# Two-layer transformer trunk: mixed attention and seven-product block-matrix squared-ReLU feed-forward

A Trainium2 kernel in Tile, and a series of changes to it. Each change is traced through the code, then its result is given.

Each of two layers runs attention over two kinds of heads and then a feed-forward part in four groups; both feed-forward products use seven block forms ("11", "x3" and so on), the first one from group 1 on. _Weights.next hands out weight units in the order of _UNITS, each split into float32r high and low parts, and callbacks registered with then mostly refill or sum the raw buffers after a unit's split. TensorE takes three matmuls per weight product into PSUM banks tagged "mm", "s", "t" and "o". The activations go to sides, with chunks of x, or in group 0 two of the spots, as scratch, and gather adds finished banks, scaled by r2, into the y tiles. Tile derives the ordering from the tiles' reads and writes in code order.

## The inputs

The reference program's inputs, by name, type and shape:

~~~text
x: float32 [1, 512, 1024]
w_in: float32 [2, 1024, 3072]
w_o: float32 [2, 1024, 1024]
attn_norm: float32 [2, 1024]
subln_norm: float32 [2, 128]
lam_q1: float32 [2, 64]
lam_k1: float32 [2, 64]
lam_q2: float32 [2, 64]
lam_k2: float32 [2, 64]
mlp_norm: float32 [2, 1024]
w_ff1: float32 [2, 1024, 4096]
w_ff2: float32 [2, 4096, 1024]
final_norm: float32 [1024]
~~~

## The kernel

This version passes the check below. Parts that the changes do not touch are left out, as marked.

~~~python
import math
from contextlib import ExitStack
import concourse.bass as bass
import concourse.tile as tile
from concourse import mybir
from concourse.masks import make_identity
from concourse._compat import with_exitstack
F32 = mybir.dt.float32
F32R = mybir.dt.float32r
BF16 = mybir.dt.bfloat16
AF = mybir.ActivationFunctionType
ALU = mybir.AluOpType
AX = mybir.AxisListType
PSUM = bass.MemoryType.PSUM
P = 128
S = 512
D = 1024
L = 2
FF = 4096
KC = D // P
FC = FF // P
GROUPS = 4
GP = FC // GROUPS // 2
EPS = 1e-6
SCALE = 0.125
NEG = -1.0e30
MMC = 0.000422
ORDER = ("d0", "w0", "d1", "d2", "d3", "w2", "s0", "u0", "s1", "s2", "s3", "u2")
LAG2, LAG3, KSB = 2, 3, 8
MTB = 1
TB = 6
WARM = 8
RA, RB = (24, 26), (32, 31)
MAN = ()
_CTX = {}
DLY_R, DLY_D, DLY_S, DLY_Q = 3.5, 10.2, 9.0, 6.0
TAIL, ATT, DENSE, CAP = 6.0, 53.0, 145.0, 0.1
FORMS = ("11", "x3", "x2", "21", "x1", "x4", "22")
FORMS2 = ("11", "x3", "21", "x2", "x1", "x4", "22")
SIDE = {"11": 0, "x4": 1, "21": 2, "x1": 3, "x3": 4, "x2": 5, "22": 6}
HOME = {"11": 0, "x1": 0, "x3": 1, "x2": 1, "x4": 1, "22": 2, "21": 2}
CHAIN = {"11": "X", "x2": "X", "x1": "X", "22": "X", "x3": "V", "x4": "V", "21": "Y"}
SUMS = {"11": (1, 0), "x3": (0, 1), "x2": (0, 0), "21": (1, 0), "x1": (0, 1), "x4": (0, 0), "22": (1, 1)}
QUADS = ("11", "12", "22", "21")
SBQ, SBK, SBV, DFQ, DFK, DFV = (i * 512 for i in range(6))
def _unit_list():
    units = []
    def qk(l, cq, ck, b):
        units.append(("p", l, cq + b * P))
        units.append(("p", l, ck + b * P))
    for l in range(L):
        for item in ORDER:
            b = int(item[1])
            if item[0] == "d":
                units.append(("x", l, b, 0))
                units.append(("x", l, b, 1))
            elif item[0] == "s":
                qk(l, SBQ, SBK, b)
            else:
                for half in range(2):
                    units.append(("v", l, (SBV if item[0] == "u" else DFV) + b * P, half))
        for half in (1, 0):
            for j in range(4):
                units.append(("o", l, half, j))
        for g in range(GROUPS):
            if g == 0:
                units.extend(("1", l, f) for f in range(2 * GP))
            else:
                units.extend(("s", l, g, j, form) for j in range(2) for form in FORMS)
            for form in FORMS2:
                for c in range(GP // 2):
                    units.append(("f", l, g, form, c))
    return units
_UNITS = _unit_list()
_INDEX = {u: i for i, u in enumerate(_UNITS)}
_RING = [i for i, u in enumerate(_UNITS) if u[0] not in "fs"]
_SLOT = {u: n for n, u in enumerate(_RING)}
_QUAD = [(l, g, q, c) for l in range(L) for g in range(GROUPS) for c in range(GP // 2) for q in QUADS]
_FIRST = [(l, g, j, q) for l in range(L) for g in range(1, GROUPS) for j in range(2) for q in QUADS]
class _Weights:
    def __init__(self, nc, dram, rawp, splp):
        self.nc, self.dram, self.rawp = nc, dram, rawp
        self.loaded = self.split = self.used = self.turn = 0
        self.raw, self.tiles, self.home, self.then = {}, {}, {}, {}
        self.depth = 3
        self.limit = len(_RING) // L
        self.eager = False
        self.pools = [splp]
        self.owner = {}
        self.rest_of = {}
    def load(self, n):
        while self.loaded < min(n, self.limit):
            i = _RING[self.loaded]
            t = self.rawp.tile([P, 1024], F32, tag="raw", name=f"raw{i}")
            self.nc.sync.dma_start(t, self.dram[self.loaded])
            self.raw[i] = t
            self.loaded += 1
    def round(self, o, src):
        if self.eager:
            return self.nc.vector.tensor_copy(o, src)
        return self.nc.scalar.activation(o, src, AF.Copy)
    def split_part(self, i, a, b):
# ... lines 103 to 105 left out
        if i not in self.tiles:
# ... lines 107 to 109 left out
            hi = self.pools[k // 2].tile([P, 1024], F32R, tag="whi", name=f"whi{i}")
            lo = self.pools[k // 2].tile([P, 1024], F32R, tag="wlo", name=f"wlo{i}")
# ... lines 112 to 117 left out
    def spot(self, i):
        n = 2 * len(self.pools) if _UNITS[i][0] in "1fs" else 2
        return self.turn % n if self.turn < n else 0
    def do_split(self, n, ahead=None):
        while self.split < min(n, len(_UNITS)):
# ... lines 123 to 133 left out
            for fn in self.then.pop(i, ()):
                fn()
    def next(self, kind, alone=False):
        i = self.used
        assert _UNITS[i][0] in kind
        self.used += 1
        if i > 0 and not alone:
            self.do_split(i + 2 * len(self.pools), i)
        return self.tiles.pop(i)
@with_exitstack
def trunk(ctx, tc, opened, xT, w, w2, w1, gfin, lamv, cos, sin, out):
    nc = tc.nc
    cp = ctx.enter_context(tc.tile_pool(name="cp", bufs=1))
    wraw = ctx.enter_context(tc.tile_pool(name="wraw", bufs=3))
    wspl = ctx.enter_context(tc.tile_pool(name="wspl", bufs=2))
    ps = ctx.enter_context(tc.tile_pool(name="ps", bufs=2, space=PSUM))
    dp = ctx.enter_context(tc.tile_pool(name="dp", bufs=1, space=bass.MemoryType.DRAM))
# ... lines 151 to 153 left out
    def bank(tag, name):
        if tag == "any":
            tag = ("mm", "s", "s", "mm", "s")[turn[0] % 5]
            turn[0] += 1
        ring[0] += tag == "s"
        return ps.tile([P, 512], F32, tag=tag, name=name, bufs=banks[tag])
    if MAN:
        ctx.enter_context(tc.manual_schedule(engines={getattr(mybir.EngineType, e) for e in MAN}))
    W = _Weights(nc, w, wraw, wspl)
    cp.tile([P, 32], F32, tag="lead", name="lead")
    begin = cp.tile([P, 192], F32, tag="begin", name="begin")
    g_all, W.first = begin[:, 0:64], begin[:, 64:192]
    x = cp.tile([P, KC, S], F32, tag="x", name="x")
    h_hi = cp.tile([P, KC, S], F32R, tag="h_hi", name="h_hi")
    h_lo = cp.tile([P, KC, S], F32R, tag="h_lo", name="h_lo")
    norms = cp.tile([P, 2, S], F32, tag="norms", name="norms")
    ssq, rbc = norms[:, 0, :], norms[:, 1, :]
    waves = cp.tile([P, 2, S], F32, tag="waves", name="waves")
    cos_t, sin_t = waves[:, 0, :], waves[:, 1, :]
    edge = cp.tile([P, S], F32, tag="edge", name="edge")
    ident = edge[:, 384:512]
    lam_sm = cp.tile([P, L, 2], F32, tag="lamsm", name="lam_sm")
    lam_ex = cp.tile([P, L, 2], F32, tag="lamex", name="lam_ex")
    raws = [wraw.tile([P, 1024], F32, tag="raw", name=f"raw{i}") for i in range(2)]
# ... lines 178 to 188 left out
    mhalf = cp.tile([P, 4], F32, tag="mhalf", name="mhalf")
    nc.vector.memset(mhalf, -0.5)
    nc.gpsimd.memset(edge[:, 0:384], 0.0)
    prime = cp.tile([P, 1], F32, tag="prime", name="prime")
# ... lines 193 to 197 left out
    def gcol(which, l, c):
        i = {"attn": l * 8, "mlp": 16 + l * 8, "final": 32, "sub": 40 + l}[which] + c
        return g_all[:, i : i + 1]
    nlam = cp.tile([P, L], F32, tag="nlam", name="nlam")
    gsub = cp.tile([P, L], F32, tag="gsub", name="gsub")
    rcol = cp.tile([P, 4], F32, tag="rcol", name="rcol")
    ms = cp.tile([P, 4], F32, tag="ms", name="ms")
    mean = cp.tile([P, 4], F32, tag="mean", name="mean")
    r2 = cp.tile([P, 4], F32, tag="r2", name="r2")
    fin = cp.tile([P, 24], F32, tag="fin", name="fin")
    cp.tile([P, 24], F32, tag="trail", name="trail")
    def split(hi, lo, src):
        a = nc.scalar.activation(hi, src, AF.Copy)
        nc.vector.tensor_tensor(out=lo, in0=src, in1=hi.bitcast(F32), op=ALU.subtract)
        return a
    def split_less(hi, lo, src):
        a = nc.scalar.activation(hi, src, AF.Copy, scale=-1.0)
        nc.vector.scalar_tensor_tensor(
            out=lo, in0=src, scalar=-1.0, in1=hi.bitcast(F32), op0=ALU.mult, op1=ALU.subtract)
        return a
    def make_h(c, g):
        a = nc.scalar.activation(h_hi[:, c, :], x[:, c, :], AF.Copy, scale=g)
        return a, nc.vector.scalar_tensor_tensor(
            out=h_lo[:, c, :], in0=x[:, c, :], scalar=g, in1=h_hi[:, c, :].bitcast(F32),
            op0=ALU.mult, op1=ALU.subtract)
    def add_sq(c, first, sqt, eng=nc.gpsimd):
        if first:
            return nc.scalar.activation(ssq, x[:, c, :], AF.Square), None
        sq = sqt("sq")
        s = nc.scalar.activation(sq, x[:, c, :], AF.Square)
        return s, eng.tensor_tensor(out=ssq, in0=ssq, in1=sq, op=ALU.add)
    def behind(a, b):
        tc.add_manual_dep(a.ins, b.ins.name, mybir.DependencyInfo(
            mybir.DependencyClass.NoSync, mybir.DependencyReason.DATA), reason="order")
# ... lines 232 to 245 left out
    def rms_square(src, name):
        pt = bank("t", "rs_" + name)
        for j in range(4):
            nc.tensor.transpose(pt[:, j * P : (j + 1) * P], src[:, j * P : (j + 1) * P], ident)
        nc.vector.tensor_reduce(out=mean, in_=pt.rearrange("p (j f) -> p j f", j=4), axis=AX.X, op=ALU.add)
        nc.vector.tensor_scalar(out=mean, in0=mean, scalar1=1.0 / D, scalar2=EPS, op0=ALU.mult, op1=ALU.add)
        nc.vector.reciprocal(r2, mean)
    def rms_b(bc, name, col, tag="t"):
        pt = bank(tag, "rb_" + name)
        for j in range(4):
            nc.tensor.transpose(pt[:, j * P : (j + 1) * P], col[:, j : j + 1].to_broadcast([P, P]), ident)
        nc.scalar.copy(bc, pt)
    def three(pt, a, b, first, last, goes_on=False):
        ah, al = a
        bh, bl = b
        nc.tensor.matmul(pt, ah, bh, start=first, stop=False, skip_group_check=goes_on)
        nc.tensor.matmul(pt, ah, bl, start=False, stop=False, skip_group_check=goes_on)
        nc.tensor.matmul(pt, al, bh, start=False, stop=last, skip_group_check=goes_on)
    def hpair(c):
        return h_hi[:, c, :], h_lo[:, c, :]
    def wpair(u, c, n=P):
        return u[0][:, c * n : (c + 1) * n], u[1][:, c * n : (c + 1) * n]
    def block(name, tag="mm"):
        pt = bank(tag, name)
        u = W.next("px" if name[0] == "p" else "1")
        for c in range(KC):
            three(pt, wpair(u, c), hpair(c), c == 0, c == KC - 1)
            yield pt if c == KC - 1 else None
    def constants(a2):
        nc.sync.dma_start(cos_t, cos)
        nc.sync.dma_start(sin_t, sin)
        lam_in = a2.tile([P, L * 4 * 64], F32, tag="t", name="lam_in", bufs=TB)
        nc.sync.dma_start(lam_in, lamv.partition_broadcast(P))
        lam4 = lam_in.rearrange("p (l j d) -> p l j d", l=L, j=4)
        lam_pr = a2.tile([P, L, 2, 128], F32, tag="t", name="lam_pr", bufs=TB)[:, :, :, 0:64]
# ... lines 281 to 291 left out
    for l in range(L):
        with ExitStack() as actx:
            am = actx.enter_context(tc.tile_pool(name=f"am{l}", bufs=1))
            ap_ = actx.enter_context(tc.tile_pool(name=f"at{l}", bufs=1))
            a2 = actx.enter_context(tc.tile_pool(name=f"a2{l}", bufs=2))
            a3 = actx.enter_context(tc.tile_pool(name=f"a3{l}", bufs=2))
            md_hi = am.tile([P, 4, S], F32R, tag="mdh", name=f"mdh{l}")
            md_lo = ap_.tile([P, 4, S], F32R, tag="mdl", name=f"mdl{l}")
            vs = ap_.tile([P, 4, 8, P], F32R, tag="vs", name=f"vs{l}")
            vd_hi = ap_.tile([P, 4, 512], F32R, tag="vdh", name=f"vdh{l}")
            vd_lo = ap_.tile([P, 4, 512], F32R, tag="vdl", name=f"vdl{l}")
            ms_hi, ms_lo = vd_hi, vd_lo
            xh, xl = (ap_.tile([P, 896], F32R, tag=f"x{n}", name=f"x{n}{l}") for n in "hl")
            zh, zl = (ap_.tile([P, 512], F32R, tag=f"z{n}", name=f"z{n}{l}") for n in "hl")
            nc.gpsimd.memset(zh[:, 0:128].bitcast(F32), 0.0)
            nc.gpsimd.memset(zl[:, 0:128].bitcast(F32), 0.0)
            def tt(name):
                return a2.tile([P, S], F32, tag="t", name=name, bufs=TB)
            def parts(name):
                return a2.tile([P, 2, 2, S], F32R, tag="hl", name=name)
# ... lines 312 to 402 left out
            def defer(delay, fn):
                later.append((clock[0] + delay, fn))
                later.sort(key=lambda e: e[0])
            def stack_tiles(kind, b, which):
                nm = f"{l}{kind}{b}{which}"
                out = [a2.tile([P, 2, S], F32R, tag="st" + which, name="st" + nm)]
                if which == "k":
                    out.append(a2.tile([P, 2, S], F32R, tag="kl", name="kl" + nm))
                stacks[(kind, b, which)] = out
                return out
            def move(dst, src):
                nc.sync.dma_start(dst.bitcast(F32), src.bitcast(F32))
# ... lines 415 to 471 left out
            def s1_sb(u):
# ... lines 473 to 475 left out
                for i in (2 * half, 2 * half + 1):
# ... lines 477 to 480 left out
                    keep = a2.tile([P, S], F32, tag="ks", name="keep" + nm, bufs=KSB)
                    sig = a2.tile([P, S], F32, tag="ks", name="sig" + nm, bufs=KSB)
                    C = a3.tile([P, S + 1], F32, tag="C", name="C" + nm)
# ... lines 484 to 492 left out
            def s1_df(u):
# ... lines 494 to 496 left out
                if half == 0:
                    tops[b] = a3.tile([P, 4], F32, tag="top", name=f"top{l}{b}", bufs=3)
                top = tops[b]
                for i in (2 * half, 2 * half + 1):
                    wd = P * (i + 1)
                    nm = f"{l}d{b}{i}"
                    sm = a3.tile([P, 5], F32, tag="sm", name="sm" + nm, bufs=4)
# ... lines 504 to 506 left out
                    for m in range(2):
                        pt = bank("s", f"S{nm}{m}") if both is None else both[:, 256 * m : 256 * m + 256]
                        scores(pt, st, m, i)
                        p = a2.tile([P, S], F32, tag="ks", name=f"p{nm}{m}", bufs=KSB)
# ... lines 511 to 539 left out
            def table(fn, last):
                a = nc.scalar.activation(prime, mhalf[:, 0:1], fn)
                behind(a, last)
# ... lines 543 to 560 left out
            def s3(u, parts_):
# ... lines 562 to 584 left out
                if half == 1:
                    o = heads.pop(key)
                    if kind == "s":
                        if m == 0:
                            heads[("mt", b)] = a2.tile([P, S], F32, tag="mt", name=f"mt{l}{b}", bufs=MTB)
# ... lines 590 to 595 left out
                    else:
                        os_ = a2.tile([P, S], F32, tag="mt", name=f"os{l}{b}", bufs=MTB)
# ... lines 598 to 600 left out
                        rc = a3.tile([P, 4], F32, tag="rc", name=f"rc{l}{b}")
# ... lines 602 to 613 left out
            def ok(key):
                return ready.get(key, 1e9) <= clock[0]
            late = []
            def start_norm():
                b, os_, sqo, rc = late[0]
                floor = a3.tile([P, 4], F32, tag="floor", name=f"floor{l}{b}")
                nc.vector.scalar_tensor_tensor(
                    out=floor, in0=tops[b], scalar=EPS, in1=tops[b], op0=ALU.mult, op1=ALU.mult)
                rms_a(sqo, 1.0 / P, rc, f"d{l}{b}", floor)
                return 0.43
            def finish():
                b, os_, _, rc = late.pop(0)
                rb = tt(f"rb{l}{b}")
                rms_b(rb, f"d{l}{b}", rc, "s")
                nc.gpsimd.tensor_mul(os_, os_, rb)
                split(md_hi[:, b, :], md_lo[:, b, :], os_)
                return 0.43
# ... lines 631 to 642 left out
            def values(u, parts_):
                while not ok(("v" + u["kind"], u["b"])):
                    yield 0
                yield from s3(u, parts_)
# ... lines 647 to 705 left out
                def walk(name, kind, b, which):
                    tag = "s" if step in (16, 32) else "mm"
                    if kind in "wu":
                        for _ in values_of(kind, b, ("s", "s") if step == 16 else ("mm", "mm")):
                            yield None
                    else:
                        yield from block(name, tag)
# ... lines 713 to 759 left out
        with ExitStack() as fctx:
            fe = fctx.enter_context(tc.tile_pool(name=f"fe{l}", bufs=1))
            fp = fctx.enter_context(tc.tile_pool(name=f"ff{l}", bufs=1))
            f2 = fctx.enter_context(tc.tile_pool(name=f"f2{l}", bufs=2))
            last = l == L - 1
            y = {q: (fe if q == (0, 0) else fp).tile([P, 2, 512], F32, tag=f"y{q[0]}{q[1]}", name=f"y{q[0]}{q[1]}_{l}")
                 for q in ((0, 0), (1, 0), (0, 1), (1, 1))}
            def quad(g, q, c):
                return w2[((l * GROUPS + g) * GP // 2 + c) * len(QUADS) + QUADS.index(q)]
            kept = {(k, c): fp.tile([P, 1024], F32, tag=f"q{k}{c}", name=f"q{k}{c}_{l}")
                    for k in range(3) for c in range(GP // 2) if (k, c) != (2, 1)}
            kept[(2, 1)] = waves.rearrange("p a t -> p (a t)")
            sides = [[fp.tile([P, 7, 2, 256], F32R, tag=f"A{n}{j}", name=f"A{n}{j}_{l}") for n in "hl"] for j in range(2)]
            hx = [fp.tile([P, 3, 4, 256], F32R, tag=f"hx{n}", name=f"hx{n}_{l}") for n in "hl"]
            def fetch(g, form, c):
                t = W.raw[_INDEX[("f", l, g, form, c)]] = kept[(HOME[form], c)]
                nc.sync.dma_start(t, quad(g, "12" if form == "x3" else form, c))
                if form == "x3":
                    nc.gpsimd.dma_start(t, quad(g, "22", c), accum_op=ALU.add)
            def grow(g, form, q, c):
                t = W.raw[_INDEX[("f", l, g, form, c)]] = kept[(HOME[form], c)]
                if q == form:
                    nc.sync.dma_start(t, quad(g, q, c))
                else:
                    nc.gpsimd.dma_start(t, quad(g, q, c), accum_op=ALU.add)
            def on_chip(g, c):
                t = W.raw[_INDEX[("f", l, g, "x4", c)]] = kept[(1, c)]
                nc.vector.tensor_tensor(out=t, in0=t, in1=kept[(2, c)], op=ALU.add)
            def then(unit, fn, *args):
                W.then.setdefault(_INDEX[unit], []).append(lambda: fn(*args))
            groups = [(g, j) for g in range(1, GROUPS) for j in range(2)]
            spots = {"d": kept[(2, 1)], "e": norms.rearrange("p a t -> p (a t)")}
            serves = {"a": ("11", "x2"), "b": ("x1",), "c": ("22",), "d": ("21", "x4"), "e": ("x3",)}
            def bring(n, role):
                if n == len(groups):
                    return
                if role not in spots:
                    spots[role] = wraw.tile([P, 1024], F32, tag="raw", name=f"first_{role}{l}")
                g, j = groups[n]
                quads = {"a": ("11",), "b": ("12",), "c": ("22",), "d": ("21",), "e": ("12", "22")}[role]
                for q in quads:
                    at = w1[_FIRST.index((l, g, j, q))]
                    if q == quads[0]:
                        nc.sync.dma_start(spots[role], at)
                    else:
                        nc.gpsimd.dma_start(spots[role], at, accum_op=ALU.add)
                for form in serves[role]:
                    W.raw[_INDEX[("s", l, g, j, form)]] = spots[role]
            def add(to, by):
                nc.vector.tensor_tensor(out=spots[to], in0=spots[to], in1=spots[by], op=ALU.add)
            def skip():
                W.turn = (W.turn + 1) % 4
            def let_load():
                W.limit += len(_RING) // L if not last else 0
                W.load(W.loaded + W.depth)
            for k in (1, 2):
                then(("1", l, k), skip)
            for k, role in ((5, "a"), (6, "b"), (7, "c")):
                then(("1", l, k), bring, 0, role)
            then(("f", l, 0, "x2", 1), bring, 0, "e")
            for n, (g, j) in enumerate(groups):
                then(("s", l, g, j, "x3"), add, "b", "a")
                then(("s", l, g, j, "x3"), add, "a", "e")
                then(("s", l, g, j, "x3"), bring, n + 1, "e")
                then(("s", l, g, j, "21"), add, "d", "a")
                then(("s", l, g, j, "21"), bring, n + 1, "a")
                then(("s", l, g, j, "x1"), bring, n + 1, "b")
                then(("s", l, g, j, "22"), bring, n + 1, "c")
                if j == 0:
                    then(("f", l, g - 1, "22", 1), bring, n, "d")
                    then(("s", l, g, j, "x4"), bring, n + 1, "d")
                else:
                    then(("s", l, g, j, "x4"), fetch, g, "21", 1)
            then(("s", l, GROUPS - 1, 1, "22"), let_load)
            if not last:
                then(("f", l, GROUPS - 1, "22", 1), nc.sync.dma_start, cos_t, cos)
                then(("f", l, GROUPS - 1, "22", 1), nc.sync.dma_start, sin_t, sin)
            for g in range(GROUPS):
                for c in range(GP // 2):
                    then(("f", l, g, "11", c), grow, g, "x1", "12", c)
                    then(("f", l, g, "x3", c), grow, g, "x2", "11", c)
                    then(("f", l, g, "x2", c), on_chip, g, c)
                    then(("f", l, g, "x2", c), grow, g, "22", "22", c)
                    if g + 1 < GROUPS:
                        then(("f", l, g, "x1", c), fetch, g + 1, "11", c)
                        then(("f", l, g, "x4", c), fetch, g + 1, "x3", c)
                        if c == 0:
                            then(("f", l, g, "22", c), fetch, g + 1, "21", c)
            for c in range(GP // 2):
                fetch(0, "11", c)
            W.pools.append(f2)
            if not last:
                park = dp.tile([KC, P, S], F32, tag="park", name="park")
                for c in range(KC):
                    nc.sync.dma_start(park[c], x[:, c, :])
            def tt2(out, a, b, op):
                return nc.vector.tensor_tensor(out=out, in0=a, in1=b, op=op)
            def evict_whole(pt, k):
                pair, which = k // 2, k % 2
                F = spots["de"[pair % 2]].rearrange("p (a t) -> p a t", a=4)
                hi, lo = (e[:, :, pair % 2, :] for e in sides[pair // 2])
                t = F[:, 2 * which : 2 * which + 2, :].rearrange("p a t -> p (a t)")
                nc.scalar.activation(t, pt, AF.Relu)
                nc.scalar.activation(t, t, AF.Square)
                if which == 0:
                    split(hi[:, 0, :], lo[:, 0, :], F[:, 1, :])
                    return
                split(hi[:, 1:3, :], lo[:, 1:3, :], F[:, 2:4, :])
                tt2(F[:, 1, :], F[:, 1, :], F[:, 0, :], ALU.subtract)
                tt2(F[:, 0, :], F[:, 2, :], F[:, 0, :], ALU.subtract)
                tt2(F[:, 2, :], F[:, 2, :], F[:, 1, :], ALU.add)
                tt2(F[:, 3, :], F[:, 2, :], F[:, 3, :], ALU.subtract)
                split(hi[:, 3:5, :], lo[:, 3:5, :], F[:, 0:2, :])
                split_less(hi[:, 5, :], lo[:, 5, :], F[:, 2, :])
                split(hi[:, 6, :], lo[:, 6, :], F[:, 3, :])
            ta, tb_, tc_ = (kept[k].rearrange("p (a t) -> p a t", a=4) for k in ((1, 0), (1, 1), (2, 0)))
            early, late_ = slice(0, 256), slice(256, 512)
            h_forms = {"11": [e[:, 0:4, late_] for e in (h_hi, h_lo)], "x4": [e[:, 4:8, early] for e in (h_hi, h_lo)],
                       "21": [e[:, 4:8, late_] for e in (h_hi, h_lo)], "x1": [e[:, 0:4, early] for e in (h_hi, h_lo)],
                       "x3": [e[:, 0] for e in hx], "x2": [e[:, 1] for e in hx], "22": [e[:, 2] for e in hx]}
            def scaled(out, c0, half, other, op):
                for c in range(4):
                    nc.vector.scalar_tensor_tensor(
                        out=out[:, c, :], in0=x[:, c0 + c, half], scalar=gcol("mlp", l, c0 + c), in1=other[:, c, :],
                        op0=ALU.mult, op1=op)
            def h_form(k):
                if k == 1:
                    for c in range(4):
                        nc.scalar.activation(ta[:, c, :], x[:, c, early], AF.Copy, scale=gcol("mlp", l, c))
                    scaled(tb_, 0, late_, ta, ALU.subtract)
                elif k == 2:
                    scaled(tc_, 4, early, ta, ALU.subtract)
                    split(*h_forms["x3"], tb_)
                elif k == 3:
                    scaled(ta, 0, late_, tc_, ALU.add)
                elif k == 4:
                    scaled(tb_, 4, late_, ta, ALU.subtract)
                    split_less(*h_forms["x2"], ta)
                elif k == 5:
                    split_less(*h_forms["22"], tb_)
                elif k == 6:
                    for c in range(GP // 2):
                        fetch(0, "x3", c)
                elif k == 7:
                    split(*h_forms["x1"], tc_)
                    for c in range(GP // 2):
                        fetch(0, "21", c)
            def temp(k, name):
                if k == 3:
                    return bank("o", name)
                while ring[0] % 3 != k:
                    bank("s", "skip")
                return bank("s", name)
            def chunk(j, k):
                return x[:, ((4, 5, 6, 7), (4, 5, 0, 1))[j][k], :]
            def quad_group(g, j, banks_):
                nm = f"{l}{g}{j}"
                X, V, Y = (temp(k, f"{n}{nm}") for k, n in zip(banks_, "XVY"))
                sx, v3 = x[:, 2, :], x[:, 3, :]
                F = [chunk(j, k) for k in range(4)]
                both = x[:, 4:8, :].rearrange("p (a b) t -> p a b t", b=2)[:, :, 0, :]
                if j:
                    both = x.rearrange("p (a b) t -> p a b t", b=4)[:, :, 0, :]
                hi, lo = ([e[:, k, :, :].rearrange("p a t -> p (a t)") for k in range(7)] for e in sides[j])
                for form in FORMS:
                    u = W.next("s")
                    to = {"x3": V, "x4": V, "21": Y}.get(form, X)
                    h = h_forms[form]
                    for pr in range(2):
                        for c in range(4):
                            at = 512 * pr + P * c
                            three(to[:, 256 * pr : 256 * pr + 256], (u[0][:, at : at + P], u[1][:, at : at + P]),
                                  (h[0][:, c, :], h[1][:, c, :]),
                                  form in ("11", "x3") and pr == c == 0, pr == 1 and c == 3, True)
                    if form == "11":
                        nc.scalar.copy(Y, X)
                    elif form == "x3":
                        nc.scalar.copy(v3, V)
                    elif form == "x2":
                        nc.scalar.copy(sx, X)
                    elif form == "21":
                        nc.scalar.activation(F[1], Y, AF.Relu)
                        nc.scalar.activation(F[1], F[1], AF.Square)
                        split(hi[0], lo[0], F[1])
                    elif form == "x1":
                        nc.vector.scalar_tensor_tensor(
                            out=F[2], in0=X, scalar=-1.0, in1=v3, op0=ALU.mult, op1=ALU.subtract)
                    elif form == "x4":
                        tt2(F[0], V, sx, ALU.add)
                        nc.scalar.activation(both, both, AF.Relu)
                        nc.scalar.activation(both, both, AF.Square)
                        split(hi[1], lo[1], F[2])
                        tt2(F[1], F[1], F[0], ALU.subtract)
                        tt2(F[0], F[2], F[0], ALU.subtract)
                        tt2(F[2], F[2], F[1], ALU.add)
                        split(sides[j][0][:, 3:5, :, :].rearrange("p k a t -> p (k a t)"),
                              sides[j][1][:, 3:5, :, :].rearrange("p k a t -> p (k a t)"),
                              x[:, 4:6, :].rearrange("p c t -> p (c t)"))
                    else:
                        nc.scalar.activation(F[3], X, AF.Relu, scale=-1.0)
                        nc.scalar.activation(F[3], F[3], AF.Square)
                    if j and form in ("11", "x3", "x2"):
                        rest_of_forms(0, {"11": "21", "x3": "x2", "x2": "22"}[form])
            def rest_of_forms(j, form):
                F = [chunk(j, k) for k in range(4)]
                hi, lo = ([e[:, k, :, :].rearrange("p a t -> p (a t)") for k in range(7)] for e in sides[j])
                if form == "21":
                    split(hi[2], lo[2], F[3])
                elif form == "x2":
                    split_less(hi[5], lo[5], F[2])
                elif form == "22":
                    tt2(F[3], F[2], F[3], ALU.subtract)
                    split(hi[6], lo[6], F[3])
            fresh = set() if last else set(y)
            def place(tb, j):
                return y[(tb // 2, j)][:, tb % 2, :]
            def gather(quad, banks_, rs=(0, 1)):
                steps = []
                for r in rs:
                    tb = 2 * quad[0] + r
                    o, by = place(tb, quad[1]), r2[:, tb : tb + 1]
                    if quad in fresh:
                        steps.append(nc.scalar.activation(o, banks_[r], AF.Copy, scale=by))
                    else:
                        steps.append(nc.vector.scalar_tensor_tensor(
                            out=o, in0=banks_[r], scalar=by, in1=o, op0=ALU.mult, op1=ALU.add))
                if 1 in rs:
                    fresh.discard(quad)
                return steps
            def forth(tb, j):
                pt = bank("t", f"xT{tb}{j}")
                for k in range(4):
                    nc.tensor.transpose(pt[:, k * P : (k + 1) * P], x[:, 4 * j + k, tb * P : (tb + 1) * P], ident)
                nc.scalar.activation(place(tb, j), pt, AF.Copy, scale=-1.0 if j else 1.0)
            columns, rests = {}, []
            def back(c):
                pt = bank("t", f"yT{l}{c}")
                for tb in range(4):
                    nc.tensor.transpose(pt[:, tb * P : (tb + 1) * P], place(tb, c // 4)[:, c % 4 * P : (c % 4 + 1) * P], ident)
                columns[c] = nc.vector.tensor_tensor(
                    out=x[:, c, :], in0=x[:, c, :], in1=pt, op=ALU.add if c < 4 else ALU.subtract)
                return make_h(c, gcol("attn", l + 1, c))
            def square(tb, j):
                return nc.scalar.activation(
                    ft(f"junk{tb}{j}"), place(tb, j), AF.Square, accum_out=fin[:, 4 * tb + 4 + j : 4 * tb + 5 + j])
            def last_row(banks_):
                half = [place(3, 1)[:, 0:256], banks_[1][:, 0:256]]
                m = [fin[:, n : n + 1] for n in (16, 17, 18, 19, 0)]
                by = r2[:, 3:4]
                add = nc.vector.scalar_tensor_tensor(
                    out=half[0], in0=banks_[0][:, 0:256], scalar=by, in1=half[0], op0=ALU.mult, op1=ALU.add)
                ends = [nc.scalar.activation(
                    ft(f"junk3{n}")[:, 0:256], half[n], AF.Square, scale=by if n else 1.0,
                    accum_out=m[4] if n else m[1]) for n in range(2)]
                part = nc.vector.tensor_scalar(
                    out=m[2], in0=m[0], scalar1=m[1], scalar2=D * EPS, op0=ALU.add, op1=ALU.add)
                whole = nc.vector.tensor_tensor(out=m[4], in0=m[4], in1=m[2], op=ALU.add)
                nc.gpsimd.tensor_tensor(out=m[3], in0=m[4], in1=mhalf[:, 0:1], op=ALU.pow)
                return add, ends, part, whole
            def store_last(bank_):
                o = place(3, 1)
                done = store(3, 0, True)
                for n in range(2):
                    cols = slice(256 * n, 256 * n + 256)
                    nc.vector.scalar_tensor_tensor(
                        out=o[:, cols], in0=bank_[:, 0:256] if n else o[:, cols],
                        scalar=fin[:, 19:20], in1=x[:, 0, 0:256] if n else gf[1][:, cols], op0=ALU.mult, op1=ALU.mult)
                    nc.sync.dma_start(out[3, :, 512 + 256 * n : 768 + 256 * n], o[:, cols])
                return done
            def root(tb):
                m = [fin[:, 4 * tb + 4 + n : 4 * tb + 5 + n] for n in range(4)]
                s = nc.vector.tensor_scalar(
                    out=m[2], in0=m[0], scalar1=m[1], scalar2=D * EPS, op0=ALU.add, op1=ALU.add)
                nc.gpsimd.tensor_tensor(out=m[3], in0=m[2], in1=mhalf[:, 0:1], op=ALU.pow)
                return s
            def weigh(tb, j):
                o = place(tb, j)
                return nc.vector.tensor_mul(o, o, gf[j])
            def store(tb, j, weighed):
                o = place(tb, j)
                r = fin[:, 4 * tb + 7 : 4 * tb + 8]
                if weighed:
                    done = nc.scalar.activation(o, o, AF.Copy, scale=r)
                else:
                    done = nc.vector.scalar_tensor_tensor(
                        out=o, in0=o, scalar=r, in1=gf[j], op0=ALU.mult, op1=ALU.mult)
                (nc.scalar if (tb, j) == (3, 0) else nc.sync).dma_start(out[tb, :, 512 * j : 512 * j + 512], o)
                return done
            def in_order(*steps):
                for p, q in zip(steps[1:], steps):
                    behind(p, q)
            gf = [x[:, 2, :], x[:, 3, :]]
            def ft(name):
                n = turn[0] = turn[0] + 1
                return x[:, 4 + n % 4, :]
            for g in range(GROUPS):
                end = g == GROUPS - 1
                turn[0] = 0
                if g:
                    p_, q_, r_, s_ = r_, s_, p_, q_
                    quad_group(g, 0, (p_, q_, r_))
                    quad_group(g, 1, (s_, r_, q_))
                    rest_of_forms(1, "21")
                else:
                    for k in range(2 * GP):
                        for n, pt in enumerate(block(f"f{l}_{g}_{k}", "any")):
                            if (k, n) == (1, 0):
                                rms_square(ssq, f"m{l}")
                        evict_whole(pt, k)
                        h_form(k)
                        if last and k > 3:
                            for tb in (2 * (k % 2), 2 * (k % 2) + 1):
                                forth(tb, 1 - k // 6)
                    p_, q_, r_, s_ = ring[0] % 3, 3, (ring[0] + 1) % 3, (ring[0] + 2) % 3
                    held_on = {"Y": [bank("t", f"Y{l}{r}") for r in range(2)], "V": [bank("mm", f"V{l}{r}") for r in range(2)]}
                chains = {"X": [temp(k, f"X{l}{g}{k}") for k in (p_, q_)], **held_on}
                for form in FORMS2:
                    total, to = SUMS[form], chains[CHAIN[form]]
                    opens = form == "11" or g == 0 and form in ("x3", "21")
                    if form == "x4" and not end:
                        to = [temp(k, f"W{l}{g}{k}") for k in (r_, s_)]
                        opens = True
                    work = [(c, i, r, 0) for c in range(GP // 2) for i in range(2) for r in range(2)]
                    tail = end and form == "22"
                    if tail and last:
                        gather(total, to)
                        to = [temp(k, f"Z{l}{k}") for k in (r_, s_)]
                        opens = True
                        work = [(c, i, r, n) for r, n in ((0, 0), (1, 1), (1, 2)) for c in range(GP // 2) for i in range(2)]
                        halves = [to[1], bank("mm", "half")]
                        nc.tensor.matmul(
                            halves[1][:, 0:256], zeros[:, 0:128], zeros[:, 128:384], start=True, stop=False)
                        seed = nc.scalar.activation(
                            halves[1][:, 0:256], place(3, 1)[:, 256:512], AF.Copy, scale=mean[:, 3:4])
                    elif end and last and form == "x4":
                        work.sort(key=lambda e: e[2])
                    held = {}
                    for n, (c, i, r, part) in enumerate(work):
                        if c not in held:
                            held[c] = W.next("f")
                        u = held[c]
# ... lines 1101 to 1109 left out
                        if tail and last and n == 3:
                            squares.append(square(0, 0))
                            first += [root(0), store(0, 0, False), came[1]]
                            squares += [seed, store(0, 1, True), square(1, 0)]
                            first += [root(1), store(1, 0, False), *gather(total, to, (0,))]
                            squares += [store(1, 1, True), square(2, 1)]
                            first.append(root(2))
                        if end and not last and form == "22" and n % 2:
                            h = back(n // 2)
                            rests.append(h[1])
                            halfway = h
                    if tail:
                        break
                    if end or form not in ("x3", "21"):
                        came = gather(total, to)
                    if g and form in ("11", "x3"):
                        rest_of_forms(1, "x2" if form == "11" else "22")
                    if end and not last and form in ("21", "x2"):
                        for c in range(4 * (form == "x2"), 4 * (form == "x2") + 4):
                            nc.sync.dma_start(x[:, c, :], park[c])
                    if end and last and form == "x3":
                        for c in range(2):
                            nc.sync.dma_start(gf[c], gfin[512 * c : 512 * c + 512].partition_broadcast(P))
                    if end and last and form == "x2":
                        in_order(
                            W.last[0], nc.scalar.activation(gf[0], gf[0], AF.Copy, scale=math.sqrt(D)),
                            nc.scalar.activation(gf[1], gf[1], AF.Copy, scale=-math.sqrt(D)),
                            nc.scalar.activation(x[:, 0, 0:256], gf[1][:, 256:512], AF.Copy, scale=r2[:, 3:4]))
                    if end and last and form == "x1":
                        done = ((2, 0), (3, 0), (0, 1), (1, 1))
                        squares = [square(*e) for e in done]
                        weighed = [weigh(*e) for e in done]
                    elif end and last and form == "x4":
                        first = [came[0]]
            if last:
                add_, ends, piece, whole = last_row(halves)
                in_order(*first, add_, piece, store(2, 1, False), whole)
                in_order(*squares, *ends, store(2, 0, True), store_last(halves[1]))
            else:
                W.pools.pop()
                behind(W.rest_of[W.used + 1], columns[0])
                behind(rests[0], columns[1])
                us = [W.next("x", i == 1) for i in range(2)]
                pts = [bank("mm", f"p{l + 1}{i}") for i in range(2)]
                gather((1, 1), to)
                for n in range(KC):
                    if n in (3, 5):
# ... lines 1157 to 1214 left out
def kernel(**inputs):
# ... lines 1216 to 1223 left out
    for name, a in laid.items():
        arrays[f"in_{name}"] = a
        args.append(nc.dram_tensor(f"in_{name}", a.shape, _mybir.dt.from_np(a.dtype), kind="ExternalInput").ap())
    args.append(nc.dram_tensor("out_xT", (4, P, D), F32, kind="ExternalOutput").ap())
# ... lines 1228 to 1232 left out
~~~

## The check

Each version is built for the chip and then run in the instruction-level simulator with its race detector on. The run must end, and the outputs must be finite and agree with the reference within bounds. A version can fail by a data race (a PSUM bank conflict among them), a semaphore race, a deadlock, NaN or inf, wrong values, a read of memory that it has not written, or a refusal by the build. The simulator fills memory that was never written with NaN and refuses most reads of bytes that still belong to an earlier tile. Tile gives a tile its slot at its first write; tiles of one tag take their slots in the order in which the code first writes them, while other ready work may be reordered; a deadlock over slots is found when the kernel is built.

## Change 1, to the kernel above

~~~diff
--- before.py
+++ after.py
@@ -36,7 +36,6 @@
 DLY_R, DLY_D, DLY_S, DLY_Q = 3.5, 10.2, 9.0, 6.0
 TAIL, ATT, DENSE, CAP = 6.0, 53.0, 145.0, 0.1
 FORMS = ("11", "x3", "x2", "21", "x1", "x4", "22")
-FORMS2 = ("11", "x3", "21", "x2", "x1", "x4", "22")
 SIDE = {"11": 0, "x4": 1, "21": 2, "x1": 3, "x3": 4, "x2": 5, "22": 6}
 HOME = {"11": 0, "x1": 0, "x3": 1, "x2": 1, "x4": 1, "22": 2, "21": 2}
 CHAIN = {"11": "X", "x2": "X", "x1": "X", "22": "X", "x3": "V", "x4": "V", "21": "Y"}
@@ -67,7 +66,7 @@
                 units.extend(("1", l, f) for f in range(2 * GP))
             else:
                 units.extend(("s", l, g, j, form) for j in range(2) for form in FORMS)
-            for form in FORMS2:
+            for form in FORMS:
                 for c in range(GP // 2):
                     units.append(("f", l, g, form, c))
     return units
@@ -782,9 +781,6 @@
                     nc.sync.dma_start(t, quad(g, q, c))
                 else:
                     nc.gpsimd.dma_start(t, quad(g, q, c), accum_op=ALU.add)
-            def on_chip(g, c):
-                t = W.raw[_INDEX[("f", l, g, "x4", c)]] = kept[(1, c)]
-                nc.vector.tensor_tensor(out=t, in0=t, in1=kept[(2, c)], op=ALU.add)
             def then(unit, fn, *args):
                 W.then.setdefault(_INDEX[unit], []).append(lambda: fn(*args))
             groups = [(g, j) for g in range(1, GROUPS) for j in range(2)]
@@ -818,7 +814,7 @@
                 then(("1", l, k), bring, 0, role)
             then(("f", l, 0, "x2", 1), bring, 0, "e")
             for n, (g, j) in enumerate(groups):
-                then(("s", l, g, j, "x3"), add, "b", "a")
+                then(("s", l, g, j, "11"), add, "b", "a")
                 then(("s", l, g, j, "x3"), add, "a", "e")
                 then(("s", l, g, j, "x3"), bring, n + 1, "e")
                 then(("s", l, g, j, "21"), add, "d", "a")
@@ -838,8 +834,8 @@
                 for c in range(GP // 2):
                     then(("f", l, g, "11", c), grow, g, "x1", "12", c)
                     then(("f", l, g, "x3", c), grow, g, "x2", "11", c)
-                    then(("f", l, g, "x2", c), on_chip, g, c)
-                    then(("f", l, g, "x2", c), grow, g, "22", "22", c)
+                    then(("f", l, g, "x2", c), grow, g, "x4", "21", c)
+                    then(("f", l, g, "21", c), grow, g, "22", "22", c)
                     if g + 1 < GROUPS:
                         then(("f", l, g, "x1", c), fetch, g + 1, "11", c)
                         then(("f", l, g, "x4", c), fetch, g + 1, "x3", c)
@@ -958,18 +954,18 @@
                     else:
                         nc.scalar.activation(F[3], X, AF.Relu, scale=-1.0)
                         nc.scalar.activation(F[3], F[3], AF.Square)
-                    if j and form in ("11", "x3", "x2"):
-                        rest_of_forms(0, {"11": "21", "x3": "x2", "x2": "22"}[form])
-            def rest_of_forms(j, form):
-                F = [chunk(j, k) for k in range(4)]
-                hi, lo = ([e[:, k, :, :].rearrange("p a t -> p (a t)") for k in range(7)] for e in sides[j])
-                if form == "21":
-                    split(hi[2], lo[2], F[3])
-                elif form == "x2":
-                    split_less(hi[5], lo[5], F[2])
-                elif form == "22":
-                    tt2(F[3], F[2], F[3], ALU.subtract)
-                    split(hi[6], lo[6], F[3])
+            def rest_of_forms(form):
+                for j in range(2):
+                    F = [chunk(j, k) for k in range(4)]
+                    hi, lo = ([e[:, k, :, :].rearrange("p a t -> p (a t)") for k in range(7)] for e in sides[j])
+                    if form == "":
+                        split_less(hi[5], lo[5], F[2])
+                    elif form == "11":
+                        split(hi[2], lo[2], F[3])
+                    elif form == "x3":
+                        tt2(F[3], F[2], F[3], ALU.subtract)
+                    elif form == "x2":
+                        split(hi[6], lo[6], F[3])
             fresh = set() if last else set(y)
             def place(tb, j):
                 return y[(tb // 2, j)][:, tb % 2, :]
@@ -1059,7 +1055,7 @@
                     p_, q_, r_, s_ = r_, s_, p_, q_
                     quad_group(g, 0, (p_, q_, r_))
                     quad_group(g, 1, (s_, r_, q_))
-                    rest_of_forms(1, "21")
+                    rest_of_forms("")
                 else:
                     for k in range(2 * GP):
                         for n, pt in enumerate(block(f"f{l}_{g}_{k}", "any")):
@@ -1073,7 +1069,7 @@
                     p_, q_, r_, s_ = ring[0] % 3, 3, (ring[0] + 1) % 3, (ring[0] + 2) % 3
                     held_on = {"Y": [bank("t", f"Y{l}{r}") for r in range(2)], "V": [bank("mm", f"V{l}{r}") for r in range(2)]}
                 chains = {"X": [temp(k, f"X{l}{g}{k}") for k in (p_, q_)], **held_on}
-                for form in FORMS2:
+                for form in FORMS:
                     total, to = SUMS[form], chains[CHAIN[form]]
                     opens = form == "11" or g == 0 and form in ("x3", "21")
                     if form == "x4" and not end:
@@ -1122,19 +1118,18 @@
                         break
                     if end or form not in ("x3", "21"):
                         came = gather(total, to)
-                    if g and form in ("11", "x3"):
-                        rest_of_forms(1, "x2" if form == "11" else "22")
-                    if end and not last and form in ("21", "x2"):
-                        for c in range(4 * (form == "x2"), 4 * (form == "x2") + 4):
+                    if g:
+                        rest_of_forms(form)
+                    if end and not last and form in ("x2", "21"):
+                        for c in range(4 * (form == "21"), 4 * (form == "21") + 4):
                             nc.sync.dma_start(x[:, c, :], park[c])
                     if end and last and form == "x3":
                         for c in range(2):
                             nc.sync.dma_start(gf[c], gfin[512 * c : 512 * c + 512].partition_broadcast(P))
                     if end and last and form == "x2":
-                        in_order(
-                            W.last[0], nc.scalar.activation(gf[0], gf[0], AF.Copy, scale=math.sqrt(D)),
-                            nc.scalar.activation(gf[1], gf[1], AF.Copy, scale=-math.sqrt(D)),
-                            nc.scalar.activation(x[:, 0, 0:256], gf[1][:, 256:512], AF.Copy, scale=r2[:, 3:4]))
+                        nc.scalar.activation(gf[0], gf[0], AF.Copy, scale=math.sqrt(D))
+                        nc.scalar.activation(gf[1], gf[1], AF.Copy, scale=-math.sqrt(D))
+                        nc.scalar.activation(x[:, 0, 0:256], gf[1][:, 256:512], AF.Copy, scale=r2[:, 3:4])
                     if end and last and form == "x1":
                         done = ((2, 0), (3, 0), (0, 1), (1, 1))
                         squares = [square(*e) for e in done]
~~~

The change runs both weight products in the order FORMS, builds the second product's "x4" weights by accumulating DMA instead of on_chip, and spreads rest_of_forms for both halves over the forms. Two things are to be checked: whether kept[(1, c)] and kept[(2, c)] hold each form's sum when it is split, and whether chunks of x keep F[2] and F[3] until rest_of_forms reads them.

The unit list and the form loop both follow FORMS, so W.next returns tiles in the order used, and do_split closes each unit with its callbacks. kept[(1, c)] starts as quads 12 and 22 for "x3". After that split grow adds 11 for "x2", and after the "x2" split it adds 21 for "x4". kept[(2, c)] holds 21 until its own split, and only then does grow load 22. Tile orders each DMA behind the split that read the same bytes, so each form finds its sum. In the first product, add of "a" into "b" follows the "11" split, while "a" is still 11.

chunk puts F[2] and F[3] at x 6 and 7 for j = 0, at 0 and 1 for j = 1. quad_group(g, 1, ...) writes x 0 to 5 only. F[2] is last read after "x3" and F[3] after "x2". park refills 0 to 3 behind that call and 4 to 7 after "21"; gf takes 2 and 3, x[:, 0, 0:256] is written after "x2", and ft starts after "x1". Slices 5, 2 and 6 precede their forms.

Verdict: it passes the check.

Result: the version passed the check.

## Change 2, on top of change 1

~~~diff
--- before.py
+++ after.py
@@ -1052,7 +1052,6 @@
                 end = g == GROUPS - 1
                 turn[0] = 0
                 if g:
-                    p_, q_, r_, s_ = r_, s_, p_, q_
                     quad_group(g, 0, (p_, q_, r_))
                     quad_group(g, 1, (s_, r_, q_))
                     rest_of_forms("")
@@ -1079,7 +1078,7 @@
                     tail = end and form == "22"
                     if tail and last:
                         gather(total, to)
-                        to = [temp(k, f"Z{l}{k}") for k in (r_, s_)]
+                        to = [bank("s", f"Z{l}"), bank("o", f"Z{l}")]
                         opens = True
                         work = [(c, i, r, n) for r, n in ((0, 0), (1, 1), (1, 2)) for c in range(GP // 2) for i in range(2)]
                         halves = [to[1], bank("mm", "half")]
@@ -1116,10 +1115,7 @@
                             halfway = h
                     if tail:
                         break
-                    if end or form not in ("x3", "21"):
-                        came = gather(total, to)
-                    if g:
-                        rest_of_forms(form)
+                    came = gather(total, to)
                     if end and not last and form in ("x2", "21"):
                         for c in range(4 * (form == "21"), 4 * (form == "21") + 4):
                             nc.sync.dma_start(x[:, c, :], park[c])
@@ -1137,8 +1133,8 @@
                     elif end and last and form == "x4":
                         first = [came[0]]
             if last:
-                add_, ends, piece, whole = last_row(halves)
-                in_order(*first, add_, piece, store(2, 1, False), whole)
+                add, ends, part, whole = last_row(halves)
+                in_order(*first, add, part, store(2, 1, False), whole)
                 in_order(*squares, *ends, store(2, 0, True), store_last(halves[1]))
             else:
                 W.pools.pop()
~~~

The change stops swapping p_, q_, r_, s_, takes the Z banks directly by tag, calls gather after every form, removes the rest_of_forms(form) call and renames two results. Two things are to be checked: whether every slice of sides is written for its own group before a form reads it, and whether each partial sum in held_on reaches each of its quadrants of y exactly once.

quad_group writes slices 0, 1, 3 and 4 of sides[j], and rest_of_forms("") writes slice 5. Slices 2 and 6 came from rest_of_forms("11") and rest_of_forms("x2"), and the line rest_of_forms(form) that made those calls is gone. SIDE sends "21" to slice 2 and "22" to slice 6. In groups 1 to 3 both forms therefore multiply their own weights by the activations that evict_whole left for group 0, which are finite but belong to another group.

held_on is built once, in group 0, and opens is true for "x3" and "21" only at g == 0, so V and Y run on through all four groups. The version it starts from gathers them only at end. Now gather adds the whole running bank to o each time: group 0's part enters that quadrant of y four times, group 1's three times, group 2's twice, group 3's once.

This fault is met first, since "x3" of group 1 is gathered before "21" of group 1 reads a stale slice. Both leave plausible finite numbers and a wrong output.

Verdict: it gives wrong values.

Result: the version gave wrong values.

~~~text
output 0 (1, 512, 1024): relative error 1.078e+00 (under 2e-2 is asked for); farthest at (0, 249, 807): -10.786270141601562 for 7.355042457580566
~~~

## Change 3, to the kernel above

~~~diff
--- before.py
+++ after.py
@@ -64,9 +64,8 @@
                 units.append(("o", l, half, j))
         for g in range(GROUPS):
             if g == 0:
-                units.extend(("1", l, f) for f in range(2 * GP))
-            else:
-                units.extend(("s", l, g, j, form) for j in range(2) for form in FORMS)
+                units.extend(("1", l, f) for f in range(GP))
+            units.extend(("s", l, g, j, form) for j in range(g == 0, 2) for form in FORMS)
             for form in FORMS2:
                 for c in range(GP // 2):
                     units.append(("f", l, g, form, c))
@@ -76,7 +75,7 @@
 _RING = [i for i, u in enumerate(_UNITS) if u[0] not in "fs"]
 _SLOT = {u: n for n, u in enumerate(_RING)}
 _QUAD = [(l, g, q, c) for l in range(L) for g in range(GROUPS) for c in range(GP // 2) for q in QUADS]
-_FIRST = [(l, g, j, q) for l in range(L) for g in range(1, GROUPS) for j in range(2) for q in QUADS]
+_FIRST = [(l, g, j, q) for l in range(L) for g in range(GROUPS) for j in range(g == 0, 2) for q in QUADS]
 class _Weights:
     def __init__(self, nc, dram, rawp, splp):
         self.nc, self.dram, self.rawp = nc, dram, rawp
@@ -787,7 +786,7 @@
                 nc.vector.tensor_tensor(out=t, in0=t, in1=kept[(2, c)], op=ALU.add)
             def then(unit, fn, *args):
                 W.then.setdefault(_INDEX[unit], []).append(lambda: fn(*args))
-            groups = [(g, j) for g in range(1, GROUPS) for j in range(2)]
+            groups = [(g, j) for g in range(GROUPS) for j in range(g == 0, 2)]
             spots = {"d": kept[(2, 1)], "e": norms.rearrange("p a t -> p (a t)")}
             serves = {"a": ("11", "x2"), "b": ("x1",), "c": ("22",), "d": ("21", "x4"), "e": ("x3",)}
             def bring(n, role):
@@ -812,11 +811,10 @@
             def let_load():
                 W.limit += len(_RING) // L if not last else 0
                 W.load(W.loaded + W.depth)
-            for k in (1, 2):
+            bring(0, "d")
+            for k, role in ((1, "a"), (2, "b"), (3, "c")):
                 then(("1", l, k), skip)
-            for k, role in ((5, "a"), (6, "b"), (7, "c")):
                 then(("1", l, k), bring, 0, role)
-            then(("f", l, 0, "x2", 1), bring, 0, "e")
             for n, (g, j) in enumerate(groups):
                 then(("s", l, g, j, "x3"), add, "b", "a")
                 then(("s", l, g, j, "x3"), add, "a", "e")
@@ -883,27 +881,20 @@
                         out=out[:, c, :], in0=x[:, c0 + c, half], scalar=gcol("mlp", l, c0 + c), in1=other[:, c, :],
                         op0=ALU.mult, op1=op)
             def h_form(k):
-                if k == 1:
+                if k == 0:
                     for c in range(4):
                         nc.scalar.activation(ta[:, c, :], x[:, c, early], AF.Copy, scale=gcol("mlp", l, c))
                     scaled(tb_, 0, late_, ta, ALU.subtract)
+                    scaled(tc_, 4, early, ta, ALU.subtract)
+                elif k == 1:
+                    split(*h_forms["x3"], tb_)
+                    scaled(ta, 0, late_, tc_, ALU.add)
                 elif k == 2:
-                    scaled(tc_, 4, early, ta, ALU.subtract)
-                    split(*h_forms["x3"], tb_)
-                elif k == 3:
-                    scaled(ta, 0, late_, tc_, ALU.add)
-                elif k == 4:
                     scaled(tb_, 4, late_, ta, ALU.subtract)
                     split_less(*h_forms["x2"], ta)
-                elif k == 5:
+                else:
                     split_less(*h_forms["22"], tb_)
-                elif k == 6:
-                    for c in range(GP // 2):
-                        fetch(0, "x3", c)
-                elif k == 7:
                     split(*h_forms["x1"], tc_)
-                    for c in range(GP // 2):
-                        fetch(0, "21", c)
             def temp(k, name):
                 if k == 3:
                     return bank("o", name)
@@ -958,7 +949,15 @@
                     else:
                         nc.scalar.activation(F[3], X, AF.Relu, scale=-1.0)
                         nc.scalar.activation(F[3], F[3], AF.Square)
-                    if j and form in ("11", "x3", "x2"):
+                    if (g, j) == (0, 1):
+                        n = FORMS.index(form)
+                        if n < 2 and last:
+                            for tb in (2 * n, 2 * n + 1):
+                                forth(tb, 1)
+                        if n == 1:
+                            for f_, c in (("11", 0), ("11", 1), ("x3", 0), ("x3", 1), ("21", 0)):
+                                fetch(0, f_, c)
+                    elif j and form in ("11", "x3", "x2"):
                         rest_of_forms(0, {"11": "21", "x3": "x2", "x2": "22"}[form])
             def rest_of_forms(j, form):
                 F = [chunk(j, k) for k in range(4)]
@@ -1061,16 +1060,19 @@
                     quad_group(g, 1, (s_, r_, q_))
                     rest_of_forms(1, "21")
                 else:
-                    for k in range(2 * GP):
+                    for k in range(GP):
                         for n, pt in enumerate(block(f"f{l}_{g}_{k}", "any")):
                             if (k, n) == (1, 0):
                                 rms_square(ssq, f"m{l}")
+                                bring(0, "e")
                         evict_whole(pt, k)
                         h_form(k)
-                        if last and k > 3:
-                            for tb in (2 * (k % 2), 2 * (k % 2) + 1):
-                                forth(tb, 1 - k // 6)
-                    p_, q_, r_, s_ = ring[0] % 3, 3, (ring[0] + 1) % 3, (ring[0] + 2) % 3
+                        if last and k > 1:
+                            for tb in (2 * k - 4, 2 * k - 3):
+                                forth(tb, 0)
+                    p_, q_, r_, s_ = (ring[0] + 2) % 3, (ring[0] + 1) % 3, 3, ring[0] % 3
+                    quad_group(0, 1, (s_, r_, q_))
+                    rest_of_forms(1, "21")
                     held_on = {"Y": [bank("t", f"Y{l}{r}") for r in range(2)], "V": [bank("mm", f"V{l}{r}") for r in range(2)]}
                 chains = {"X": [temp(k, f"X{l}{g}{k}") for k in (p_, q_)], **held_on}
                 for form in FORMS2:
@@ -1122,7 +1124,7 @@
                         break
                     if end or form not in ("x3", "21"):
                         came = gather(total, to)
-                    if g and form in ("11", "x3"):
+                    if form in ("11", "x3"):
                         rest_of_forms(1, "x2" if form == "11" else "22")
                     if end and not last and form in ("21", "x2"):
                         for c in range(4 * (form == "x2"), 4 * (form == "x2") + 4):
~~~

The change computes half of group 0's first product with quad_group(0, 1) instead of whole blocks, and moves the related bring, fetch, h_form and forth calls. Two things are to be checked: whether spots["d"] and spots["e"] keep the weights from bring(0, ...) until they are split, and whether every chunk of x has been read by its earlier users before quad_group(0, 1) overwrites it.

The setup line bring(0, "d") loads quad 21 of group (0, 1) into spots["d"], which is kept[(2, 1)]. The "1" units take positions 0 to 3 and "21" is position 7. With two pools, next asks do_split for at most four units from its own, fewer where a spot is still taken: block 3 reaches position 5, and position 7 waits for quad_group's first W.next("s"). Before that, evict_whole for k = 0 and 1 uses spots["d"] as F and writes all 1024 columns. The split of "21" therefore reads combinations of squared activations. spots["e"] keeps what bring(0, "e") loaded only until evict_whole for k = 2 writes its first 512 columns, and block 3 splits "x3", at position 5, after that; the callback bring(1, "e") follows that split, and evict_whole for k = 3 overwrites these weights of group (1, 0).

The chunks of x are safe: h_form last reads x at k = 2, forth(tb, 0) runs at k = 2 and 3, and forth(tb, 1) runs after "11" and "x3", before "21" writes F[1].

F[1] is x[:, 5, :]. The false weights grow as the square of the residual, Y as its cube, and Square as its sixth power. r2 removes only two powers, so layer 0 leaves a fourth power in x. Layer 1 raises that to the sixth again, a twenty-fourth power in all, which can pass the fp32 range: Relu zeroes the negative elements, and Square turns large positive ones into inf.

Verdict: it produces NaN or inf.

Result: the version produced NaN or inf.

~~~text
NonfiniteError: dt.float32@x_71_set+2560:[[4096, 128], [1, 512]]_acted has 30120 nonfinite elements, 45.95947265625%
~~~

## Change 4, on top of change 1

This one passes the check and is taken as given; later changes start from it.

~~~diff
--- before.py
+++ after.py
@@ -1052,7 +1052,6 @@
                 end = g == GROUPS - 1
                 turn[0] = 0
                 if g:
-                    p_, q_, r_, s_ = r_, s_, p_, q_
                     quad_group(g, 0, (p_, q_, r_))
                     quad_group(g, 1, (s_, r_, q_))
                     rest_of_forms("")
@@ -1136,6 +1135,7 @@
                         weighed = [weigh(*e) for e in done]
                     elif end and last and form == "x4":
                         first = [came[0]]
+                p_, q_, r_, s_ = (r_, s_, p_, q_) if not end else (p_, q_, r_, s_)
             if last:
                 add_, ends, piece, whole = last_row(halves)
                 in_order(*first, add_, piece, store(2, 1, False), whole)
~~~

## Change 5, on top of change 4

~~~diff
--- before.py
+++ after.py
@@ -1135,7 +1135,6 @@
                         weighed = [weigh(*e) for e in done]
                     elif end and last and form == "x4":
                         first = [came[0]]
-                p_, q_, r_, s_ = (r_, s_, p_, q_) if not end else (p_, q_, r_, s_)
             if last:
                 add_, ends, piece, whole = last_row(halves)
                 in_order(*first, add_, piece, store(2, 1, False), whole)
~~~

The change removes the swap of p_, q_, r_, s_, so that all groups of a layer use the bank numbers set in group 0. Two things are to be checked: whether gather has read the X chains on p_ and q_ before the next quad_group writes there, and whether the bank seeded by nc.scalar.copy(Y, X) has its written-bits set over all columns that "21" accumulates into.

In groups 0 to 2, form "22" ends with came = gather(total, to), which reads both X banks, on p_ and q_ = 3. Only afterwards does the code enter the next quad_group(g, 0, (p_, q_, r_)), whose X and V take banks of the same tags, and Tile holds each first write until the tile that last had its slot has been read. Inside a group the chains take p_ after X of j = 0 was read in "22", and q_ after Y of j = 1 was read in "21". W and Z take r_ and s_, whose V and X of j = 1 have been read.

"21" starts no accumulation, since only "11" and "x3" pass first. The Trainium skill's PSUM page says that a ScalarE write leaves the written-bits alone and that such a matmul adds where they are set. Y of j = 0 is on r_, which last carried the previous group's W, a chain that gather read over all 512 columns. Y of j = 1 is on q_, which last carried V of j = 0: "x3" clears the bank once and pr = 0 and 1 write both 256-column halves. The other tiles that these tags carry in the layer's feed-forward part before a Y, the whole blocks included, also have all 512 columns written after their clear, so all bits are set on whichever slot Y gets, and "21" adds onto the copied seed.

Verdict: it passes the check.

Result: the version passed the check.
